# A change to a kernel

A Trainium2 kernel in raw Bass. Each change is traced through the code before it is run; then its result is given, and at the end why.

## The inputs

From the reference program:

~~~python
D_MODEL = 1024
BATCH = 1
SEQ = 256
DEPTH = 2
N_MIXERS = 2
N_HEADS = 16
HEAD_DIM = D_MODEL // N_HEADS
BLOCK_Q = 128
POOL_WINDOWS = (2, 4, 8, 16)
N_POOL_GROUPS = len(POOL_WINDOWS)
POOL_GROUP = D_MODEL // N_POOL_GROUPS
D_FF = 2816
PLE_DIM = 256
EPS = 1e-6
CHUNK = 64
Q_BLOCK = 128
ROPE_THETA = 10000.0
LN_EPS = 1e-5
RMS_EPS = 1e-6
DN_ALPHA = (2 * DEPTH) ** 0.25
DN_BETA = (8 * DEPTH) ** -0.25
N_MLA = (DEPTH + 1) // 2
N_DSA = DEPTH // 2
MLA_HEADS = 8
MLA_NOPE = 128
MLA_ROPE = 64
MLA_V = 128
MLA_Q_RANK = 384
MLA_KV_RANK = 256
MLA_IN = MLA_Q_RANK + MLA_KV_RANK + MLA_ROPE
DSA_HEADS = 8
DSA_HEAD_DIM = D_MODEL // DSA_HEADS
IDX_HEADS = 8
IDX_DIM = 64
DSA_TOPK_MAX = 256
DSA_HD = DSA_HEADS * DSA_HEAD_DIM
DSA_IN = 3 * DSA_HD + IDX_HEADS * IDX_DIM + IDX_DIM + IDX_HEADS
PEER_HEADS = 8
PEER_NKEYS = 128
PEER_EXPERTS = PEER_NKEYS * PEER_NKEYS
PEER_QDIM = 256
PEER_TOPK = 16
PEER_TOK_BLOCK = 128
_drawn_inputs = setup_inputs
def setup_inputs(seed=0):
    out = dict(first_inputs(seed))
    for name, value in second_inputs(seed + 1).items():
        if name != "x":
            out[name + "_2"] = value
    return out
def setup_inputs(seed=0):
    import zlib
    import numpy as np
    out = dict(_drawn_inputs(seed))
    spreads = {}
    factors = {'q_norm': 3.008,
     'k_norm': 3.19,
     'norm_ple': 3.528,
     'mla_q_norm_2': 8.0,
     'mla_kv_norm_2': 8.0}
    for name, (base, spread) in spreads.items():
        noise = np.random.default_rng([zlib.crc32(name.encode()), seed]).standard_normal(out[name].shape)
        drawn = base * np.exp(spread * noise) if base else spread * noise
        out[name] = __import__('jax').numpy.asarray(drawn.astype(out[name].dtype))
    for name, factor in factors.items():
        out[name] = (out[name] * factor).astype(out[name].dtype)
    return out
~~~

## The kernel

This version passes the check below. Parts that the changes do not touch are left out, as marked.

~~~python
import numpy as np
from contextlib import ExitStack, contextmanager
import concourse.bass as bass
from concourse import mybir
F32 = mybir.dt.float32
F32R = mybir.dt.float32r
U32 = mybir.dt.uint32
ALU = mybir.AluOpType
ACT = mybir.ActivationFunctionType
AX_X = mybir.AxisListType.X
P = 128
D = 1024
T = 256
TB = T // P
KD = D // P
# ... lines 16 to 41 left out
ARENA = NK * T
# ... lines 43 to 46 left out
A_FFN = 24576
# ... lines 48 to 96 left out
Q_EARLY = 5
class Tally:
    def __init__(self, eng, start=()):
        self.eng, self.at, self.step, self.i = eng, dict(start), {}, None
    def value(self, sem):
        v = self.at.get(sem.name, 0)
        return v if self.i is None else v + self.step.get(sem.name, 0) * self.i
    def after(self, sem, n=1):
        self.at[sem.name] = self.at.get(sem.name, 0) + n
        return self.value(sem)
    skip = after
    @contextmanager
    def loop(self, turns, steps):
        base = dict(self.at)
        self.step = {s.name: n for s, n in steps}
        with self.eng.Fori(0, turns) as i:
            self.i = i
            yield i
        for name in set(self.at) | set(self.step):
            grew = self.at.get(name, 0) - base.get(name, 0)
            assert grew == self.step.get(name, 0), (name, grew, self.step.get(name, 0))
            self.at[name] = base.get(name, 0) + grew * turns
        self.i, self.step = None, {}
def program(nc, stream, x_in_dram, consts, stickc, poolc, scalec, ropec, lnc, subkeys, out):
    with ExitStack() as ctx:
        base = -(-nc.sbuf_base // 32) * 32
        hots_at = base + 4 * ARENA
        raw_at = hots_at + 4 * 2 * KD * T
        arena = ctx.enter_context(nc.sbuf_tensor("arena", [P, ARENA], F32))
        first_hot = ctx.enter_context(nc.sbuf_tensor("first_hot", [P, HOT, 4, NK], F32))
        second_hot = ctx.enter_context(nc.sbuf_tensor("second_hot", [P, HOT, 4, NK], F32))
        raw = ctx.enter_context(nc.sbuf_tensor("raw", [P, RAW, UNIT], F32))
        def in_place(name, shape, offset):
# ... lines 130 to 135 stand in the diff
        def sb(name, shape, dt=F32):
            return ctx.enter_context(nc.sbuf_tensor(name, shape, dt))
        def sem(name):
            return ctx.enter_context(nc.semaphore(name))
        x = sb("x", [P, TB, D])
        w_hi = sb("w_hi", [P, SPLIT, UNIT], F32R)
        cst = sb("cst", [P, N_CONST])
        zero = sb("zero", [1, P], F32R)
        small = sb("small", [P, 96])
        stats = sb("stats", [P, 48])
        pad = sb("pad", [P, 2048])
        hot = sb("hot", [P, 4, T])
        rank = sb("rank", [P, 112])
        rank_u = sb("rank_u", [P, 80], U32)
        ps = ctx.enter_context(nc.psum_tensor("ps", [P, 8, 512], F32))
        landed = [sem(f"landed{s}") for s in range(RAW)]
        hi_done = sem("hi_done")
        lo_done = sem("lo_done")
        unit_used = sem("unit_used")
        x_in, consts_in, stick_in, pool_in, rope_in, ln_in, subkeys_in = (
            sem(n) for n in ("x_in", "consts_in", "stick_in", "pool_in", "rope_in", "ln_in", "subkeys_in"))
        act_step = sem("act_step")
        dve_step = sem("dve_step")
        pool_step = sem("pool_step")
        pool_past = sem("pool_past")
        x_ready = sem("x_ready")
        stat_ready = sem("stat_ready")
        mean_ready = sem("mean_ready")
        var_ready = sem("var_ready")
        rstd_ready = sem("rstd_ready")
        rows_ready = sem("rows_ready")
        turned = sem("turned")
        turned_hi = sem("turned_hi")
# ... lines 169 to 174 stand in the diff
        h_lo_ready = sem("h_lo_ready")
        z_done = sem("z_done")
        ln_done = sem("ln_done")
        soft_done = sem("soft_done")
        z_used = sem("z_used")
        stay_ready = sem("stay_ready")
        c_done = sem("c_done")
        c_used = sem("c_used")
        w_exp = sem("w_exp")
        w_ready = sem("w_ready")
        o_done = sem("o_done")
        o_hi = sem("o_hi")
        i_done = sem("i_done")
        relu_done = sem("relu_done")
        relu_used = sem("relu_used")
        s_done = sem("s_done")
        s_used = sem("s_used")
        max_ready = sem("max_ready")
        e_done = sem("e_done")
        p_ready = sem("p_ready")
        p_turned = sem("p_turned")
        p_kept = sem("p_kept")
        scores_done = sem("scores_done")
        work_kept = sem("work_kept")
        scores_taken = sem("scores_taken")
        best_ready = sem("best_ready")
        gates_exp = sem("gates_exp")
        ranks_ready = sem("ranks_ready")
        hot_ready = sem("hot_ready")
        hot1_done = sem("hot1_done")
        hot2_done = sem("hot2_done")
        hot3_done = sem("hot3_done")
        gates_done = sem("gates_done")
        gates_used = sem("gates_used")
        eh_hi = sem("eh_hi")
        eh_ready = sem("eh_ready")
        out_done = sem("out_done")
        relay_in = [sem(f"relay_in{s}") for s in range(RELAY_IN)]
        relay_out = [sem(f"relay_out{s}") for s in range(RELAY_OUT)]
        relay_turned = sem("relay_turned")
        query_kept = sem("query_kept")
        score_kept = sem("score_kept")
        index_ready = sem("index_ready")
        row_in = [sem(f"row_in{s}") for s in range(ROW_RING)]
        up_copied = [sem(f"up_copied{s}") for s in range(2)]
        dot_done = sem("dot_done")
        gelu_done = sem("gelu_done")
        weight_ready = sem("weight_ready")
        diag_ready = sem("diag_ready")
        up_used = sem("up_used")
        ident = cst[:, IDENT:IDENT + P]
        iota = cst[:, IOTA:IOTA + P]
        def area(at, n):
            return arena[:, at:at + n]
        def tok(at, n):
            return area(at, TB * n).rearrange("p (b n) -> p b n", b=TB)
        def blk(at, n, w=T):
            return area(at, n * w).rearrange("p (k t) -> p k t", k=n)
        def acc(s, n=D):
            return ps[:, 4 * s:4 * s + 4, :].rearrange("p (b h) c -> p b (h c)", b=TB)[:, :, 0:n]
        diag, sq = tok(A_XN, P), tok(A_SQ, D)
        xT = blk(A_XN, KD)
# ... lines 237 to 242 stand in the diff
        ln_g, ln_b = pad[:, 0:D], pad[:, D:2 * D]
        N_PAIRS = HEADS // 2
        near = pad[:, 0:HOT * 4 * NK].rearrange("p (s n) -> p s n", n=NK)
        both_rows = nc.dram_tensor("both_rows", [NK * NK, 2 * D], F32)
        index = area(E_INDEX, PICKS).bitcast(U32)
        dots, gelus, gates, weights = (hot[:, n, :] for n in range(4))
        diags, row = blk(E_DIAG, DIAG_RING, NK), blk(E_ROWS, ROW_RING, 2 * D)
        def item_units(n):
            u = Q_EARLY + n
            return [] if n % 2 or u >= 2 * H2 else [v for v in (u, u + 1) if v < 2 * H2]
        block = ctx.enter_context(nc.Block())
        @block.sync
        def _(sp):
            sp.dma_start(x[:, :, :], x_in_dram.rearrange("(b p) d -> p b d", b=TB)).then_inc(x_in, 16)
            for u in range(RAW):
                sp.dma_start(raw[:, u, :], stream[u]).then_inc(landed[u], 16)
            with sp.Fori(1, -(-N_MAIN // RAW)) as i:
                for s in range(RAW):
                    sp.wait_ge(unit_used, i * RAW + (s - RAW + 1))
                    sp.dma_start(raw[:, s, :], stream[i * RAW + s]).then_inc(landed[s], 16)
            sp.wait_ge(x_ready, TB * (4 * DEPTH + 2 * DEPTH))
            sp.dma_start(out.rearrange("(b p) d -> p b d", b=TB), x[:, :, :]).then_inc(out_done, 16)
            sp.wait_ge(out_done, 16)
        @block.gpsimd
        def _(pool):
            t = Tally(pool)
            pool.dma_start(cst[:, :], consts).then_inc(consts_in, 16)
            pool.wait_ge(consts_in, 16)
            def power(src, dst, n):
                pool.wait_ge(var_ready, t.after(var_ready))
                pool.tensor_tensor(small[:, dst:dst + n], small[:, src:src + n],
# ... lines 274 to 318 left out
            def stick_breaking():
                m = area(A_STICKC, PAIR).unsqueeze(1).broadcast_to([P, 2, PAIR])
                soft = blk(A_SOFT, 4, PAIR)
# ... lines 322 to 350 left out
            for i in range(DEPTH):
# ... lines 352 to 380 left out
                with t.loop(T // (4 * HOT) - 1, [(gates_done, HOT), (pool_step, 1), (hot1_done, HOT)]) as n:
# ... lines 382 to 395 left out
        def _(act):
            t = Tally(act, {unit_used.name: -SPLIT})
# ... lines 398 to 401 left out
            def split(n=1):
                for _ in range(n):
                    u = units[0]
                    units[0] += 1
                    act.wait_ge(landed[u % RAW], t.after(landed[u % RAW], 16))
                    free = t.after(unit_used)
                    if u >= SPLIT:
                        act.wait_ge(unit_used, free)
                    act.activation(w_hi[:, u % SPLIT, :], raw[:, u % RAW, :], ACT.Copy).then_inc(hi_done, 1)
            def unit_steps(n):
                return [(landed[s], 16 * n // RAW) for s in range(RAW)] + [(unit_used, n)]
# ... lines 413 to 422 left out
            def turned_high(gain=None, banks=4):
                for b in range(banks):
                    act.wait_ge(turned, t.after(turned))
                    if gain is None:
                        ins = act.activation(act_hi[:, 2 * b:2 * b + 2, :], ps[:, 4 + b, :], ACT.Copy)
                    else:
                        for k in (2 * b, 2 * b + 1):
                            ins = act.activation(act_hi[:, k, :], ps[:, 4 + b, (k % 2) * T:(k % 2) * T + T],
                                                 ACT.Copy, scale=cst[:, gain + k:gain + k + 1])
                    ins.then_inc(turned_hi, 1)
            def turned_ln(n):
                for b in range(4):
                    act.wait_ge(turned, t.after(turned))
                    for k in (2 * b, 2 * b + 1):
                        g = G_LN + 2 * KD * n + k
                        ins = act.activation(xT[:, k, :], ps[:, 4 + b, (k % 2) * T:(k % 2) * T + T], ACT.Identity,
                                             scale=cst[:, g:g + 1], bias=cst[:, g + KD:g + KD + 1])
                    step(ins)
                    act.activation(act_hi[:, 2 * b:2 * b + 2, :], xT[:, 2 * b:2 * b + 2, :],
                                   ACT.Copy).then_inc(turned_hi, 1)
            def keep_turned(dst, banks, gain=1.0):
                for n, b in enumerate(banks):
                    act.wait_ge(turned, t.after(turned))
                    act.activation(dst[:, 512 * n:512 * n + 512], ps[:, b, :], ACT.Copy,
                                   scale=gain).then_inc(turned_kept, 1)
            def product_done():
                act.wait_ge(unit_used, t.value(unit_used))
            def keep_acc(dst, s, n=D, func=ACT.Copy):
                product_done()
                for b in range(TB):
                    ins = act.activation(dst[:, b, :], acc(s, n)[:, b, :], func)
                ins.then_inc(acc_kept, 1)
            def norm(g, pending=0, first=False):
                squares(pending, first)
                turned_high(G_NORM + KD * g)
# ... lines 458 to 470 stand in the diff
            def stick_breaking():
                ln = blk(A_LN, 8, PAIR)
                for first in range(0, N_PAIRS, STICK_GROUP):
                    group = range(first, first + STICK_GROUP)
                    for p in group:
                        act.wait_ge(z_done, t.after(z_done))
                        m = ln[:, 2 * (p % 4):2 * (p % 4) + 2, :]
                        step(act.activation(m, ps[:, 2 + 2 * (p % 3):4 + 2 * (p % 3), 0:PAIR], ACT.Abs))
                        ins = act.activation(m, m, ACT.Exp, scale=-1.0)
                    step(ins)
                    for p in group:
                        m = ln[:, 2 * (p % 4):2 * (p % 4) + 2, :]
                        act.activation(m, m, ACT.Ln, bias=cst[:, ONE:ONE + 1]).then_inc(ln_done, 1)
                for p in range(N_PAIRS + 1):
                    if p < N_PAIRS:
                        act.wait_ge(c_used, t.after(c_used))
                        w = logw[:, 2 * p:2 * p + 2, :]
                        act.activation(w, w, ACT.Exp).then_inc(w_exp, 1)
                    if p >= 1:
                        heads_high(p - 1, 4 + (p - 1) % 4)
            def heads_high(k, bank):
                act.wait_ge(o_done, t.after(o_done))
                act.activation(act_hi[:, k, :], ps[:, bank, 0:T], ACT.Copy).then_inc(o_hi, 1)
            def attention(sm_at, pt_at):
                sm, pT = blk(sm_at, H2, PAIR), blk(pt_at, H2, PAIR)
                for n in range(H2 + 2):
                    if n < H2:
                        act.wait_ge(max_ready, t.after(max_ready))
                        for b, (lo, hi) in enumerate(((0, P), (P, PAIR))):
                            ins = act.activation(sm[:, n, lo:hi], sm[:, n, lo:hi], ACT.Exp,
                                                 bias=stats[:, 2 * n + b:2 * n + b + 1],
                                                 accum_out=stats[:, 16 + 2 * n + b:17 + 2 * n + b])
                        ins.then_inc(e_done, 1)
                    if 1 <= n <= H2:
                        act.wait_ge(p_turned, t.after(p_turned))
                        act.activation(pT[:, n - 1, :], ps[:, 4 + (n - 1) % 2, 0:PAIR], ACT.Copy).then_inc(p_kept, 1)
# ... lines 507 to 514 left out
            def gathered():
                used = t.value(unit_used)
                def keep_query(u):
                    act.wait_ge(unit_used, used + u + 1)
                    act.activation(area(E_Q + T * u, T), ps[:, 4 + u % 2, 0:T],
                                   ACT.Copy).then_inc(query_kept, 1)
                def keep_scores(h):
                    act.wait_ge(scores_done, t.after(scores_done))
                    act.activation(area(E_S + 512 * h, 512), ps[:, 6 + h % 2, :], ACT.Copy).then_inc(score_kept, 1)
# ... lines 524 to 532 left out
                def diagonals(g):
                    act.wait_ge(weight_ready, g + 1)
                    for p in range(GROUP * g, GROUP * g + GROUP):
                        if p >= DIAG_RING:
                            act.wait_ge(up_used, p - DIAG_RING + 1)
                        act.activation(diags[:, p % DIAG_RING, :], ident, ACT.Copy,
# ... lines 539 to 597 left out
            for i in range(DEPTH):
# ... lines 599 to 602 left out
                if i == 0:
# ... lines 604 to 606 left out
                    for b in range(TB):
                        ins = act.activation(c_tok[:, b, :], acc(0, 704)[:, b, :], ACT.Copy)
# ... lines 609 to 615 left out
                    for b in range(3):
                        act.wait_ge(turned, t.after(turned))
                        for k in range(2 * b, min(2 * b + 2, 5)):
                            ins = act.activation(act_hi[:, k, :], ps[:, 4 + b, (k % 2) * T:(k % 2) * T + T],
                                                 ACT.Copy, scale=cst[:, G_MLA + k:G_MLA + k + 1])
                        if b == 2:
                            ins = act.activation(area(M_KRT, T), ps[:, 6, T:2 * T], ACT.Copy)
# ... lines 623 to 625 left out
                    for b in range(TB):
                        ins = act.activation(tok(M_QR, 512)[:, b, :], ps[:, b, :], ACT.Copy)
# ... lines 628 to 630 left out
                    for b in range(4):
                        ins = act.activation(area(A_QT + 512 * b, 512), ps[:, 4 + b, :], ACT.Copy)
# ... lines 633 to 635 left out
                    for b in range(4):
                        ins = act.activation(area(A_KT + 512 * b, 512), ps[:, b, :], ACT.Copy)
# ... lines 638 to 642 left out
                else:
                    relu = blk(S_RELU, 2, PAIR)
# ... lines 645 to 656 left out
                    act.activation(area(S_KIT, T), ps[:, 2, 0:T], ACT.Copy).then_inc(turned_kept, 1)
# ... lines 658 to 678 left out
                for n in range(2 * H2):
                    act.wait_ge(unit_used, t.value(unit_used) + 1)
                    act.activation(area(E_Q + T * n, T), ps[:, 4 + n % 4, 0:T], ACT.Copy).then_inc(work_kept, 1)
                    split()
                for r in range(8):
                    act.wait_ge(scores_done, t.after(scores_done))
                    act.activation(area(E_S + 512 * r, 512), ps[:, 4 + r % 4, :], ACT.Copy).then_inc(work_kept, 1)
                def activate(c, j):
                    act.wait_ge(unit_used, t.value(unit_used) + 1)
# ... lines 688 to 691 left out
                with t.loop(NK // turn, [(scores_taken, PAIRS)] + unit_steps(turn)) as n:
# ... lines 693 to 703 left out
                act.activation(hot[:, 0:2, :].rearrange("p a t -> p (a t)"), ps[:, 4, :], ACT.Copy).then_inc(hot_ready, 1)
                act.wait_ge(turned, t.after(turned))
                act.activation(hot[:, 2, :], ps[:, 5, 0:T], ACT.Copy).then_inc(hot_ready, 1)
                act.activation(hot[:, 3, :], ps[:, 5, 0:T], ACT.Copy, scale=-1.0).then_inc(hot_ready, 1)
# ... lines 708 to 725 left out
                with t.loop(T // (4 * HOT) - 1, [(gates_done, HOT), (act_step, HOT), (hot3_done, HOT)]) as n:
# ... lines 727 to 737 left out
                def chunk_high(c, j):
                    act.activation(act_hi[:, j, :], keep[:, bass.ds(c, 1), :].rearrange("p a t -> p (a t)"),
                                   ACT.Copy).then_inc(eh_hi, 1)
                for j in range(RING):
                    chunk_high(j, j)
                with t.loop(NK // TURN, unit_steps(TURN)) as n:
# ... lines 744 to 752 left out
        def _(dve):
# ... lines 754 to 759 left out
            def split(n=1):
                for _ in range(n):
                    u = units[0]
                    units[0] += 1
                    dve.wait_ge(hi_done, t.after(hi_done))
                    dve.tensor_tensor(w_lo[:, u % RAW, :], raw[:, u % RAW, :],
                                      w_hi[:, u % SPLIT, :].bitcast(F32), ALU.subtract).then_inc(lo_done, 1)
            def product_done(pending=0):
                dve.wait_ge(unit_used, t.at[hi_done.name] + pending - SPLIT)
            def variance(b, at, eps):
                dve.wait_ge(stat_ready, t.after(stat_ready))
                dve.tensor_scalar(small[:, b:b + 1], small[:, at + b:at + b + 1], 1.0 / D, eps, ALU.mult,
                                  ALU.add).then_inc(var_ready, 1)
            def turned_low(gain=None):
                for b in range(4):
                    dve.wait_ge(turned_hi, t.after(turned_hi))
                    if gain is None:
                        ins = dve.tensor_tensor(act_lo[:, 2 * b:2 * b + 2, :].rearrange("p k t -> p (k t)"),
                                                ps[:, 4 + b, :],
                                                act_hi[:, 2 * b:2 * b + 2, :].rearrange("p k t -> p (k t)").bitcast(F32),
# ... lines 780 to 783 left out
                    ins.then_inc(act_ready, 1)
            def low_with_gain(k, src, gain):
                return dve.scalar_tensor_tensor(act_lo[:, k, :], src, cst[:, gain + k:gain + k + 1],
                                                act_hi[:, k, :].bitcast(F32), ALU.mult, ALU.subtract)
            def turned_ln():
                for b in range(4):
                    dve.wait_ge(turned_hi, t.after(turned_hi))
                    dve.tensor_tensor(act_lo[:, 2 * b:2 * b + 2, :], xT[:, 2 * b:2 * b + 2, :],
                                      act_hi[:, 2 * b:2 * b + 2, :].bitcast(F32), ALU.subtract).then_inc(act_ready, 1)
            def norm(g, pending=0, late=0):
                for b in range(TB):
                    variance(b, 8, EPS)
                    if b == 0 and pending == 1:
                        split()
                    dve.wait_ge(rstd_ready, t.after(rstd_ready))
                    dve.tensor_scalar(diag[:, b, :], ident, small[:, 16 + b:17 + b], None,
                                      ALU.mult).then_inc(rows_ready, 1)
                    if b < pending and pending > 1:
                        split()
                split(max(0, pending - TB) + late)
                turned_low(G_NORM + KD * g)
            def ffn():
                def relay(n):
                    dve.wait_ge(relay_in[n % RELAY_IN], 16 * (n // RELAY_IN + 1))
                    if n >= RELAY_OUT:
                        dve.wait_ge(relay_out[n % RELAY_OUT], 64 * (n // RELAY_OUT))
                    dve.transpose(area(A_RELAY_OUT + UNIT * (n % RELAY_OUT), UNIT)
                                  .rearrange("p (c k s) -> p c k s", c=4, k=KD),
                                  area(A_RELAY_IN + UNIT * (n % RELAY_IN), UNIT)
                                  .rearrange("p (k c r) -> p c k r", k=KD, c=4)).then_inc(relay_turned, 1)
                def relays(c):
                    for _ in range(RELAY_PLAN[c]):
# ... lines 816 to 825 stand in the diff
                    split(units_after)
                chunk(0)
                relays(0)
                for c in range(1, FC - 1):
                    chunk(c % 2)
                    relays(c)
                chunk(1, 1)
                product_done(1)
                for b in range(TB):
                    dve.scalar_tensor_tensor(x[:, b, :], acc(0)[:, b, :], 0.5, x[:, b, :], ALU.mult,
                                             ALU.add).then_inc(x_ready, 1)
            def head_norm(rows, scale, eps):
                dve.wait_ge(acc_kept, t.after(acc_kept))
                flat = rows.rearrange("p b n -> p (b n)")
                sqf = sq.rearrange("p b n -> p (b n)")
                step(dve.tensor_tensor(sqf, flat, flat, ALU.mult))
                split()
                step(dve.tensor_reduce(small[:, 32:64], sqf.rearrange("p (h d) -> p h d", d=HD), AX_X, ALU.add))
                dve.tensor_scalar(small[:, 32:64], small[:, 32:64], scale, eps, ALU.mult,
                                  ALU.add).then_inc(var_ready, 1)
                split(4)
                dve.wait_ge(rstd_ready, t.after(rstd_ready))
                heads = flat.rearrange("p (h d) -> p h d", d=HD)
                dve.tensor_tensor(heads, heads, small[:, 64:96].unsqueeze(2).broadcast_to([P, 32, HD]),
                                  ALU.mult).then_inc(rows_ready, 1)
                split(KD - 5)
            def heads_low(k, bank):
                dve.wait_ge(o_hi, t.after(o_hi))
                dve.tensor_tensor(act_lo[:, k, :], ps[:, bank, 0:T], act_hi[:, k, :].bitcast(F32),
                                  ALU.subtract).then_inc(act_ready, 1)
            def stick_breaking():
                ln, soft = blk(A_LN, 8, PAIR), blk(A_SOFT, 4, PAIR)
# ... lines 858 to 862 left out
                for p in range(N_PAIRS):
# ... lines 864 to 868 left out
                    dve.scalar_tensor_tensor(soft[:, s, :], z, 0.0, ln[:, r, :], ALU.max,
                                             ALU.add).then_inc(soft_done, 1)
# ... lines 871 to 878 left out
            def rope(dst, src, ra, rb, at, half):
# ... lines 880 to 889 left out
                dve.tensor_tensor(dst[:, :, :, 0:half], a1, b1, ALU.subtract)
                return dve.tensor_tensor(dst[:, :, :, half:2 * half], a2, b2, ALU.add)
# ... lines 892 to 894 left out
            def attention(sm_at, mask, scale):
                sm = blk(sm_at, H2, PAIR)
                parts = ((0, P), (P, PAIR))
                for n in range(H2 + 3):
                    if n < H2:
                        dve.wait_ge(s_done, t.after(s_done))
                        ins = dve.scalar_tensor_tensor(sm[:, n, :], ps[:, n % 4, 0:PAIR], scale, mask,
                                                       ALU.mult, ALU.add)
# ... lines 903 to 918 left out
            def layer_norm(rows=False):
# ... lines 920 to 923 left out
                for b in range(TB):
                    step(dve.scalar_tensor_tensor(x[:, b, :], x[:, b, :], ALPHA, acc(0)[:, b, :], ALU.mult,
                                                  ALU.add, accum_out=small[:, 8 + b:9 + b]))
# ... lines 927 to 929 left out
                for b in range(TB):
# ... lines 931 to 934 left out
                    dve.tensor_scalar(x[:, b, :], x[:, b, :], small[:, 12 + b:13 + b], small[:, 16 + b:17 + b],
                                      ALU.add, ALU.mult).then_inc(rows_ready, 1)
            def finish_x():
                dve.wait_ge(ln_in, t.after(ln_in, 16))
                for b in range(TB):
                    xb = x[:, b, :]
                    step(dve.tensor_tensor(xb, xb, ln_g, ALU.mult))
                    dve.tensor_tensor(xb, xb, ln_b, ALU.add).then_inc(x_ready, 1)
            step(dve.memset(zero[:, :].bitcast(F32), 0.0))
            dve.wait_ge(consts_in, 16)
            for i in range(DEPTH):
# ... lines 946 to 948 left out
                if i == 0:
# ... lines 950 to 956 left out
                    for b in range(TB):
                        dve.tensor_tensor(x[:, b, :], acc(0)[:, b, :], x[:, b, :], ALU.add).then_inc(x_ready, 1)
                else:
# ... lines 960 to 964 left out
                    for b in range(TB):
                        step(dve.tensor_tensor(sq[:, b, :], acc(0)[:, b, :], area(A_SCALE, D), ALU.mult))
                        dve.tensor_tensor(x[:, b, :], sq[:, b, :], x[:, b, :], ALU.add).then_inc(x_ready, 1)
# ... lines 968 to 973 left out
                for b in range(TB):
                    step(dve.tensor_tensor(sq[:, b, :], acc(1)[:, b, :], sigma[:, b, :], ALU.mult))
                    dve.tensor_tensor(x[:, b, :], sq[:, b, :], x[:, b, :], ALU.add).then_inc(x_ready, 1)
            split(3)
            for i in range(DEPTH):
# ... lines 979 to 983 left out
                if i == 0:
# ... lines 985 to 995 left out
                    dve.tensor_scalar(small[:, 0:2], small[:, 8:10], 1.0 / Q_RANK, EPS, ALU.mult, ALU.add)
                    dve.tensor_scalar(small[:, 2:4], small[:, 10:12], 1.0 / KV_RANK, EPS, ALU.mult,
                                      ALU.add).then_inc(var_ready, 1)
# ... lines 999 to 1018 left out
                else:
# ... lines 1020 to 1036 left out
                    relu, score = blk(S_RELU, 2, PAIR), area(S_IDX, PAIR)
                    def index_score(heads):
                        for h in heads:
                            dve.wait_ge(relu_done, t.after(relu_done))
                            for b, (lo, hi) in enumerate(((0, P), (P, PAIR))):
# ... lines 1042 to 1045 left out
                                else:
                                    ins = dve.scalar_tensor_tensor(score[:, lo:hi], r, w, score[:, lo:hi],
                                                                   ALU.mult, ALU.add)
# ... lines 1049 to 1056 left out
                    step(dve.tensor_tensor(work, score, area(S_ROPE + 128, PAIR), ALU.add))
# ... lines 1058 to 1103 left out
                def second8_at(n):
# ... lines 1105 to 1108 left out
                    step(dve.tensor_tensor(grid(ca), col16(val[:, 0:16]), row16(val[:, 16:32]), ALU.add))
# ... lines 1110 to 1121 left out
                def decode(n):
# ... lines 1123 to 1128 left out
                    step(dve.tensor_reduce(pad[:, X_I1:X_I1 + 2 * T].rearrange("p (f t) -> p f t", f=2)
                                           [:, :, bass.ds(n * K16, K16)],
                                           eq.rearrange("p (f k) a -> p f k a", f=2), AX_X, ALU.add))
                def rows_gathered():
# ... lines 1133 to 1154 left out
                    def decode(n):
# ... lines 1156 to 1162 left out
                        step(dve.tensor_reduce(key.rearrange("p (f k) -> p f k", f=2),
                                               eq.rearrange("p (f k) a -> p f k a", f=2), AX_X, ALU.add))
                        dve.scalar_tensor_tensor(index[:, K16 * n:K16 * n + K16], key[:, K16:2 * K16], float(NK),
                                                 key[:, 0:K16], ALU.mult, ALU.add).then_inc(index_ready, 1)
# ... lines 1167 to 1219 left out
                with t.loop(NK // (PAIRS * SPREAD), [(hi_done, PAIRS * SPREAD), (scores_taken, PAIRS),
# ... lines 1221 to 1234 left out
                step(dve.tensor_reduce(small[:, 48:64], g3, AX_X, ALU.add))
# ... lines 1236 to 1256 left out
                with t.loop(T // (4 * HOT) - 1, [(gates_done, HOT)]) as n:
# ... lines 1258 to 1263 left out
                def chunk_low(c, j):
                    dve.wait_ge(eh_hi, t.after(eh_hi))
                    dve.tensor_tensor(act_lo[:, j, :], keep[:, bass.ds(c, 1), :].rearrange("p a t -> p (a t)"),
                                      act_hi[:, j, :].bitcast(F32), ALU.subtract).then_inc(eh_ready, 1)
                for j in range(RING):
                    chunk_low(j, j)
                with t.loop(NK // TURN, [(hi_done, TURN), (eh_hi, TURN)]) as n:
# ... lines 1271 to 1280 left out
        def _(pe):
# ... lines 1282 to 1287 left out
            def mm3(dst, lhs, rhs, first, last, **kw):
                pe.matmul(dst, lhs[0], rhs[0], start=first, stop=False, **kw)
                pe.matmul(dst, lhs[0], rhs[1], start=False, stop=False, **kw)
                return pe.matmul(dst, lhs[1], rhs[0], start=False, stop=last, **kw)
            def w(s, lo, n):
                return w_hi[:, s % SPLIT, lo:lo + n], w_lo[:, s % RAW, lo:lo + n]
            def a(k, lo=0, n=T):
                return act_hi[:, k, lo:lo + n], act_lo[:, k, lo:lo + n]
            def rows(set_, n_units, n=D, fresh=True, at=0, then={}):
                for k in range(n_units):
                    if fresh and k % 2 == 0:
                        pe.wait_ge(act_ready, t.after(act_ready))
                    s = unit()
                    for b in range(TB):
                        lhs = a(at + k, P * b, P)
                        for lo in range(0, n, 512):
                            m = min(512, n - lo)
                            ins = mm3(ps[:, 4 * set_ + 2 * b + lo // 512, 0:m], lhs, w(s, lo, m), k == 0,
                                      k == n_units - 1)
                    ins.then_inc(unit_used, 1)
                    if k in then:
                        then[k]()
            def turn(blocks, bank):
                for n, src in enumerate(blocks):
                    for b in range(TB):
                        ins = pe.transpose(ps[:, bank, T * n + P * b:T * n + P * b + P], src[:, b, :], ident)
                ins.then_inc(turned, 1)
            def turn_rows(src, banks):
                for n, bank in enumerate(banks):
                    turn([src[:, :, P * k:P * k + P] for k in (2 * n, 2 * n + 1)], bank)
            def turn_x(product=False):
                for b in range(TB):
                    pe.wait_ge(rows_ready, t.after(rows_ready))
                    for k in range(KD):
                        dst = ps[:, 4 + k // 2, T * (k % 2) + P * b:T * (k % 2) + P * b + P]
                        src = x[:, b, P * k:P * k + P]
                        if product:
                            ins = pe.matmul(dst, src, diag[:, b, :], start=True, stop=True)
                        else:
                            ins = pe.transpose(dst, src, ident)
                        if b == TB - 1 and k % 2:
                            ins.then_inc(turned, 1)
            def norm():
                turn_x(True)
            def open_acc():
                for b in range(4):
# ... lines 1334 to 1349 stand in the diff
                    for b in range(TB):
                        lhs = h_hi[:, s, P * b:P * b + P], h_lo[:, s, P * b:P * b + P]
                        for half in range(2):
                            ins = mm3(ps[:, 2 * b + half, :], lhs, w(slot, 512 * half, 512), False, last,
                                      skip_group_check=True)
                    ins.then_inc(unit_used, 1)
                gate_up(0, True)
                open_acc()
                with t.loop(5, [(lo_done, 12), (h_lo_ready, 4)]):
                    for j in range(4):
                        gate_up((j + 1) % 2)
                        down(j % 2)
                gate_up(1)
                down(0)
                down(1, True)
            def stick_breaking():
                mask_tri = area(A_STICKC + PAIR, P)
                ones = area(A_STICKC + PAIR + P, P)
                pe.wait_ge(turned_kept, t.after(turned_kept, 8))
                pe.wait_ge(stick_in, 16)
                def scores(p):
                    if p >= 3:
                        pe.wait_ge(z_used, t.after(z_used))
                    for h in range(2):
                        z, r = ps[:, 2 + 2 * (p % 3) + h, :], slice(64 * h, 64 * h + 64)
                        pe.matmul(z[:, 0:T], kT[r, p, 0:P], qT[r, p, 0:T], start=True, stop=True)
                        ins = pe.matmul(z[:, T:PAIR], kT[r, p, P:T], qT[r, p, P:T], start=True, stop=True)
                    ins.then_inc(z_done, 1)
                for p in range(3):
                    scores(p)
                for p in range(N_PAIRS):
                    if p + 3 < N_PAIRS:
# ... lines 1382 to 1403 left out
            def attention(sm_at, pt_at, terms):
                sm, pT = blk(sm_at, H2, PAIR), blk(pt_at, H2, PAIR)
# ... lines 1406 to 1441 left out
            for i in range(DEPTH):
# ... lines 1443 to 1445 left out
                if i == 0:
                    rows(0, KD)
                    rows(1, KD, fresh=False)
                    pe.wait_ge(acc_kept, t.after(acc_kept))
                    rows(0, KD, fresh=False)
# ... lines 1451 to 1457 left out
                    rows(0, KD, fresh=False)
                else:
# ... lines 1460 to 1463 left out
                    for bank in range(4):
                        for n in range(2):
                            c = slice(P * (2 * bank + n), P * (2 * bank + n) + P)
                            dst = ps[:, 4 + bank, T * n:T * n + T]
                            pe.matmul(dst, q_tok[:, 0, c], mats[:, bank, 0, :], start=True, stop=False)
                            ins = pe.matmul(dst[:, P:T], q_tok[:, 1, c], mats[:, bank, 1, P:T], start=False,
# ... lines 1470 to 1473 left out
                    for b in range(TB):
                        for g in range(4):
                            dst = ps[:, 2 * b + g // 2, T * (g % 2):T * (g % 2) + T]
                            mm3(dst, a(2 * g, P * b, P), w(s0, T * g, T), True, False)
                            ins = mm3(dst, a(2 * g + 1, P * b, P), w(s1, T * g, T), False, True)
                    ins.then_inc(unit_used, 2)
# ... lines 1480 to 1484 left out
                for n, s in enumerate((s0, s1)):
                    for b in range(TB):
                        lhs = w(sp_, T * n + P * b, P)
                        for half in range(2):
                            ins = mm3(ps[:, 4 + 2 * b + half, :], lhs, w(s, 512 * half, 512), n == 0, n == 1)
                ins.then_inc(unit_used, 3)
                t.skip(acc_kept)
            t.skip(x_ready, TB * (4 * DEPTH - 1))
            for i in range(DEPTH):
# ... lines 1494 to 1498 left out
                if i == 0:
# ... lines 1500 to 1507 left out
                    for b in range(TB):
                        mm3(ps[:, b, :], a(0, P * b, P), w(s, 0, 512), True, False)
                        ins = mm3(ps[:, b, :], a(1, P * b, P), w(s, 512, 512), False, False)
                    ins.then_inc(unit_used, 1)
                    s = unit()
                    for b in range(TB):
                        ins = mm3(ps[:, b, :], a(2, P * b, P), w(s, 0, 512), False, True)
                    ins.then_inc(unit_used, 1)
                    def head_features(first_bank, depth, at):
                        for n in range(H2 * depth):
                            if n % 8 == 0:
                                if n:
                                    ins.then_inc(unit_used, 1)
                                s = unit()
                            h, r = divmod(n, depth)
                            ins = mm3(ps[:, first_bank + h // 2, T * (h % 2):T * (h % 2) + T],
                                      w(s, P * (n % 8), P), a(at + r), r == 0, r == depth - 1)
                        ins.then_inc(unit_used, 1)
# ... lines 1526 to 1529 left out
                    rows(1, 2, fresh=False, at=3)
# ... lines 1531 to 1535 left out
                    qrT, krT = blk(M_QRT, 4), area(M_KRT, T)
# ... lines 1537 to 1540 left out
                else:
                    qiT, kiT = blk(S_IT, 4), area(S_KIT, T)
# ... lines 1543 to 1560 left out
                    rows(1, KD, fresh=False, then={3: turn_indexer})
                    pe.wait_ge(turned_kept, t.after(turned_kept, 3))
                    rows(0, KD, fresh=False, then={3: first_logits, 5: lambda: logits(range(4, H2))})
                    pe.wait_ge(relu_done, t.after(relu_done, 4))
                    rows(1, KD, fresh=False)
# ... lines 1566 to 1573 left out
                rows(0, KD, fresh=False)
                turn_x()
                def expert_features(bank, fresh=False):
                    s = unit()
                    for k in range(KD):
                        if fresh and k % 2 == 0:
                            pe.wait_ge(act_ready, t.after(act_ready))
                        ins = mm3(ps[:, 4 + bank, 0:T], w(s, P * k, P), a(k), k == 0, k == KD - 1)
                    ins.then_inc(unit_used, 1)
                def rows_gathered():
                    queries, keys = blk(E_Q, 16), blk(E_SK, 16, NK)
                    def query(u):
# ... lines 1586 to 1588 left out
                        for k in range(KD):
                            if u == 0 and k % 2 == 0:
                                pe.wait_ge(act_ready, t.after(act_ready))
                            ins = mm3(ps[:, 4 + u % 2, 0:T], w(s, P * k, P), a(k), k == 0,
                                      k == KD - 1)
                        ins.then_inc(unit_used, 1)
# ... lines 1595 to 1640 left out
                queries, keys = blk(E_Q, 16), blk(E_SK, 16, NK)
# ... lines 1642 to 1649 left out
                with t.loop(NK // TURN, [(lo_done, TURN), (work_kept, TURN)]):
# ... lines 1651 to 1671 left out
                with t.loop(T // (4 * HOT) - 1, [(hot1_done, HOT), (hot2_done, HOT), (hot3_done, HOT),
# ... lines 1673 to 1678 left out
                def expert_down(j, last=False):
                    pe.wait_ge(eh_ready, t.after(eh_ready))
                    s = unit()
                    for b in range(TB):
                        for half in range(2):
                            ins = mm3(ps[:, 2 * b + half, :], a(j, P * b, P), w(s, 512 * half, 512), False, last,
                                      skip_group_check=True)
                    ins.then_inc(unit_used, 1)
                with t.loop(NK // TURN, [(lo_done, TURN), (eh_ready, TURN)]):
# ... lines 1688 to 1822 left out
~~~

## The check

Each version is built for the chip and then run in the instruction-level simulator with its race detector on. The run must end, and the outputs must be finite and agree with the reference within bounds. A version can fail by a data race, a semaphore race, a deadlock, NaN or inf, wrong values, a read of memory that it has not written, or a refusal by the build. The simulator fills memory that was never written with NaN and refuses most reads of bytes that still belong to an earlier tile.

## Change 1, to the kernel above

~~~diff
--- before.py
+++ after.py
@@ -130,6 +130,7 @@
             return nc.alloc_sbuf_tensor_at(name, shape, F32R, offset=offset)
         act_hi = in_place("act_hi", [P, KD, T], hots_at)
         act_lo = in_place("act_lo", [P, KD, T], hots_at + 4 * KD * T)
+        act_both = in_place("act_both", [P, 2, KD, T], hots_at)
         w_lo = in_place("w_lo", [P, RAW, UNIT], raw_at)
         h_hi = in_place("h_hi", [P, 2, T], base + 4 * (A_FFN + 4 * T))
         h_lo = in_place("h_lo", [P, 2, T], base + 4 * (A_FFN + 6 * T))
@@ -169,6 +170,8 @@
         act_ready = sem("act_ready")
         turned_kept = sem("turned_kept")
         acc_kept = sem("acc_kept")
+        low_kept = sem("low_kept")
+        sum_ready = sem("sum_ready")
         silu_done = sem("silu_done")
         h_ready = sem("h_ready")
         h_hi_ready = sem("h_hi_ready")
@@ -237,6 +240,7 @@
         q_tok, k_tok, v_tok = tok(A_Q, D), tok(A_K, D), tok(A_V, D)
         qT, kT = blk(A_QT, KD), blk(A_KT, KD)
         silu, prod = blk(A_FFN, 2), blk(A_FFN + 2 * T, 2)
+        gate_up_sum, gate_up_low = blk(A_FFN + 8 * T, 2, 2 * T), blk(A_FFN + 12 * T, 2, 2 * T)
         keep = arena[:, :].rearrange("p (c t) -> p c t", t=T)
         stay, logw = blk(A_STAY, HEADS, PAIR), blk(A_LOGW, HEADS, PAIR)
         sigma = tok(A_Q, D)
@@ -458,13 +462,16 @@
             def ffn():
                 def chunk(s, units_after=1):
                     act.wait_ge(unit_used, t.value(unit_used) + units_after)
-                    act.activation(silu[:, s, :], ps[:, 4 + s, 0:T], ACT.Silu).then_inc(silu_done, 1)
+                    act.activation(gate_up_low[:, s, :].rearrange("p (n t) -> p n t", n=2),
+                                   ps[:, 4 + 2 * s:6 + 2 * s, T:2 * T], ACT.Copy).then_inc(low_kept, 1)
+                    act.wait_ge(sum_ready, t.after(sum_ready))
+                    act.activation(silu[:, s, :], gate_up_sum[:, s, 0:T], ACT.Silu).then_inc(silu_done, 1)
                     split()
                     act.wait_ge(h_ready, t.after(h_ready))
                     act.activation(h_hi[:, s, :], prod[:, s, :], ACT.Copy).then_inc(h_hi_ready, 1)
                     split(2)
                 chunk(0, 2)
-                with t.loop(5, [(h_ready, 4)] + unit_steps(12)):
+                with t.loop(5, [(h_ready, 4), (sum_ready, 4)] + unit_steps(12)):
                     for j in range(4):
                         chunk((j + 1) % 2)
                 chunk(1)
@@ -816,10 +823,15 @@
                         relay(relayed[0])
                         relayed[0] += 1
                 def chunk(s, units_after=2):
+                    dve.wait_ge(low_kept, t.after(low_kept))
+                    dve.tensor_tensor(gate_up_sum[:, s, :].rearrange("p (n t) -> p n t", n=2),
+                                      ps[:, 4 + 2 * s:6 + 2 * s, 0:T],
+                                      gate_up_low[:, s, :].rearrange("p (n t) -> p n t", n=2),
+                                      ALU.add).then_inc(sum_ready, 1)
+                    split()
                     dve.wait_ge(silu_done, t.after(silu_done))
-                    dve.tensor_tensor(prod[:, s, :], silu[:, s, :], ps[:, 4 + s, T:2 * T],
+                    dve.tensor_tensor(prod[:, s, :], silu[:, s, :], gate_up_sum[:, s, T:2 * T],
                                       ALU.mult).then_inc(h_ready, 1)
-                    split()
                     dve.wait_ge(h_hi_ready, t.after(h_hi_ready))
                     dve.tensor_tensor(h_lo[:, s, :], prod[:, s, :], h_hi[:, s, :].bitcast(F32),
                                       ALU.subtract).then_inc(h_lo_ready, 1)
@@ -1334,16 +1346,20 @@
                     pe.matmul(ps[:, b, :], zero[0:1, :], zero[0:1, :].unsqueeze(1).broadcast_to([1, 4, P]),
                               start=True, stop=False, skip_group_check=True)
             def ffn():
-                def features(dst, fresh=False):
+                def features(bank, fresh=False):
                     s = unit()
                     for k in range(KD):
                         if fresh and k % 2 == 0:
                             pe.wait_ge(act_ready, t.after(act_ready))
-                        ins = mm3(dst, w(s, P * k, P), a(k), k == 0, k == KD - 1)
+                        high, low = w(s, P * k, P)
+                        pe.matmul(ps[:, bank, :], high, act_both[:, :, k, :], start=k == 0, stop=k == KD - 1,
+                                  skip_group_check=True)
+                        ins = pe.matmul(ps[:, bank, T:2 * T], low, act_hi[:, k, :], start=False, stop=k == KD - 1,
+                                        skip_group_check=True)
                     return ins
                 def gate_up(s, fresh=False):
-                    features(ps[:, 4 + s, 0:T], fresh).then_inc(unit_used, 1)
-                    features(ps[:, 4 + s, T:2 * T]).then_inc(unit_used, 1)
+                    features(4 + 2 * s, fresh).then_inc(unit_used, 1)
+                    features(5 + 2 * s).then_inc(unit_used, 1)
                 def down(s, last=False):
                     pe.wait_ge(h_lo_ready, t.after(h_lo_ready))
                     slot = unit()
~~~

### Trace

1. The hunks, in diff order.
 - `act_both`, [P, 2, KD, T] F32R, at `hots_at`: a third name over `act_hi` and `act_lo`.
 - Two semaphores, `low_kept` and `sum_ready`.
 - `gate_up_sum` at A_FFN+8T and `gate_up_low` at A_FFN+12T, each [P, 2, 2T].
 - ACT `chunk`: copies the upper halves of banks 4+2s and 5+2s, waits for `sum_ready`, then takes Silu from SBUF. The loop steps gain `(sum_ready, 4)`.
 - DVE `chunk`: waits for `low_kept`, adds the lower halves, then runs `split()` ahead of the `silu_done` wait. The product reads SBUF.
 - PE `features`: takes a bank number and issues one 512-column matmul and one 256-column matmul per k. `gate_up` uses banks 4+2s and 5+2s.

2. Alias geometry. `act_hi` holds KD*T = 2048 words per partition (8192 bytes) from `hots_at`, and `act_lo` starts at `hots_at + 4 * KD * T`, the next byte. `act_both[:, 0, k, :]` is therefore `act_hi[:, k, :]`, and index 1 is `act_lo[:, k, :]`. `raw_at = hots_at + 4 * 2 * KD * T` confirms that both halves fit before `raw`. Are the bytes written before the read? For k=0 the PE waits on `act_ready`, which `turned_low` raises after writing `act_lo[:, 0:2]`; that write followed `turned_hi` for `act_hi[:, 0:2]`. Each even k takes the next increment, so all eight k are covered. Would an F32R read under another name or dtype be refused? `zero` is F32R, written by a memset through `bitcast(F32)` and read by matmuls as F32R, so a producer-dtype rule does not block that memset and its reads.

3. Matmul operands. The stationary operand is w_hi [P, 128]. The moving operand is [P, 2, 256] = 512 columns, the limit the Trainium skill's TensorE page gives for the moving operand, and the output is 512 fp32 = one 2 KiB bank. Both are legal.

4. Accumulation. At k=0 the high matmul has `start=True`, which clears the bank's bits, overwrites all 512 columns and sets the bits. The low matmul at k=0 has start=False onto T:2T, whose bits are set, so it adds. For k=1..7 both add. The `stop` on the k=7 high matmul precedes the low one; the PSUM page says last_mm has no effect, and `skip_group_check=True` is given on both. Result: columns 0:T hold hi·hi, and T:2T hold hi·lo + lo·hi. Their sum is the old three terms, in another order.

5. Banks at the start of ffn. The norm leaves its transposes in banks 4 to 7. `features(4, True)` writes bank 4 only after the first `act_ready`, when ACT and DVE have both read it. Bank 5 is written after all four `act_ready` waits, and so are 6 and 7. `open_acc` and `down` use banks 0 to 3, so nothing overlaps.

6. Does the ACT wait cover both banks? Units run g0 u0 | g1 u1 d0 | g2 u2 d1 and so on. With N0 units used before ffn, `chunk(0, 2)` waits for N0+2 if ACT's tally stands at N0. Each chunk adds 3 splits, so chunk c waits for N0+3c+1, and u_c is unit 2+3(c-1)+2 = 3c+1. For c=1 this is 4; for c=21 it is 64. The old DVE product read the up half with only `silu_done` behind it, so this wait already had to include the up unit. Both banks are complete when ACT copies.

7. Bank reuse. `gate_up(0)` for chunk 2 follows `down(0)`, whose `h_lo_ready` wait comes from DVE after chunk 0's `h_hi_ready`. Behind that lie `h_ready`, `silu_done`, `sum_ready` and `low_kept`, so ACT's copy and DVE's add have both completed. ACT and DVE never read one bank at once, because DVE waits for `low_kept`; meanwhile the PE works in the other pair of banks or in 0 to 3. The middle trips repeat this. After chunk 21, banks 6 and 7 are read before `down(1, True)`, and the next norm's transposes wait on `rows_ready`.

8. Can the moved DVE `split()` deadlock? It now stands before the product, and ACT's `split(2)` stands after its `h_ready` wait. If DVE's first split in a chunk needed one of those two units, both would stop. Count back from the end: ffn uses 66 units (22 gates, 22 ups, 22 downs). `product_done(1)` must mean N0+66, so DVE's `hi_done` count there is N0+SPLIT+65. DVE splits 21*3 + 2 = 65 times in ffn, so it enters with N0+SPLIT. ACT enters with the same number, since its tally is N0 with offset -SPLIT. Chunk c's first DVE split thus takes the unit of ACT's first split in chunk c, which sits after Silu and before the `h_ready` wait.

9. Can that ACT split depend on the delayed product? Its `unit_used` wait is tally+1, already met by the chunk's opening wait. In the old order too, ACT ran this split before `h_hi`, so anything it needs is independent of chunk c's `down`. The order is `sum_ready`, Silu, ACT split, `hi_done`, DVE split, product, `h_ready`. No cycle.

10. Counters. ACT waits on `sum_ready` once per chunk: one, then 4 per loop turn for 5 turns, then one, 22 in all; the step list matches, so the Tally assertion holds. DVE's Python chunks wait on `low_kept` 22 times per ffn, against ACT's 22 increments. Each semaphore has one producer engine, and each increment is consumed before the next one.

11. SBUF reuse. `gate_up_low[s]` is overwritten two chunks later, after ACT has waited on that chunk's `sum_ready`. `gate_up_sum[s]` is rewritten by DVE after it has waited on `silu_done`, and after its own product, which `h_hi_ready` proves complete. DVE's read of the sum's T:2T is its own earlier write; `silu_done` descends from `sum_ready`, so completion is established. `silu[s]` keeps its `h_ready` guard.

12. Operand rules. The ACT copy reads [P, 2, 256] from PSUM into [P, 2, 256] fp32 SBUF. The DVE add has one PSUM input and one SBUF input. The product's inputs are both SBUF, all from partition 0.

13. Arena placement. The old FFN area ends at 24576 + 2048 = 26624. The new blocks end at 24576 + 4096 = 28672, inside ARENA = 128*256 = 32768. Do relay rings or prefetched constants live in 26624..28672 during ffn? `A_RELAY_IN`, `A_RELAY_OUT`, `A_STICKC` and the rest are defined in left-out lines, so this cannot be closed, and no printed line shows a clash.

14. Weighing. Bank use, accumulation, counters and the moved split all close. The riskiest new access is the pair of arena blocks at A_FFN+8T to +16T, bounded only by ARENA in the printed lines. The riskiest ordering is the DVE split ahead of the product, closed by ACT's `split()` standing before `act.wait_ge(h_ready, ...)`. The forecast is that the version passes, with the unseen arena map as the main doubt.

Verdict before the run: it passes the check (chance of passing: 77 in 100).

### Result

The version read memory that it had not written, or went out of bounds.

~~~text
RuntimeError: Attempt to read data for sbuf tensor act_both_51 (id: 12) accessed memory that's potentially conflicting with
  - act_hi_49 (line 130, 
~~~

## Trying a fix

Step 2 raised this question and answered it wrongly. The message refuses a read through `act_both` because its bytes were last written as `act_hi`, another tensor allocated at `hots_at`. The `zero` precedent changes dtype, not tensor. `act_hi` and `act_lo` must become views of `act_both`; the cut message names only `act_hi`.

~~~diff
--- before.py
+++ after.py
@@ -129,7 +129,6 @@
         def in_place(name, shape, offset):
             return nc.alloc_sbuf_tensor_at(name, shape, F32R, offset=offset)
-        act_hi = in_place("act_hi", [P, KD, T], hots_at)
-        act_lo = in_place("act_lo", [P, KD, T], hots_at + 4 * KD * T)
         act_both = in_place("act_both", [P, 2, KD, T], hots_at)
+        act_hi, act_lo = act_both[:, 0, :, :], act_both[:, 1, :, :]
         w_lo = in_place("w_lo", [P, RAW, UNIT], raw_at)
         h_hi = in_place("h_hi", [P, 2, T], base + 4 * (A_FFN + 4 * T))
~~~

The writers of both halves and the 512-column matmul then name one tensor at unchanged addresses, so the read finds bytes owned by its own tensor. Printed uses only slice, rearrange or bitcast the halves, which views allow. A left-out use that needs a tensor handle would fail. The larger doubt is the unseen arena map: relay buffers or prefetched constants may share the new blocks above A_FFN+8T, a clash the first refusal could have hidden. Chance of passing: 70 in 100.

The patched version passed the check.

The run confirms that one allocation with two views ends the refusal, and the patched version was not run on a chip. Addresses, instructions and waits are as before, so the patch only quiets the check while the program does the same. Nothing of the change is given up: the 512-column matmul stays. The forecast's clash above A_FFN+8T was a guess at left-out lines, and none appeared in this run. No other printed place needs mending.

## Why change 1 failed

The rule that decides the case comes from the check, as the message and the repair bear out: for most reads, this matmul's among them, bytes must be read through the allocation that last wrote them, even when another allocation covers the same address.

The kernel before the change already stacks `act_hi` over the hot buffers and `w_lo` over `raw`. The printed code protects these because each read uses the name of its last writer: `w_lo` is written by the DVE split and read as `w_lo`.

Only the checker objects: the bytes are the same ones, and PE waits on `act_ready` at k = 0, 2, 4 and 6 of the first `features`. The failing version was not run on a chip.

The trace in hindsight. Step 2 computed the overlap correctly, then asked who wrote the bytes at those addresses instead of who wrote them under the name `act_both`. No printed line of the failing version writes `act_both`. The bitcast on `zero`, by which the step closed the question, is a view of one allocation.

Three printed things gave the evidence: `in_place` calls `nc.alloc_sbuf_tensor_at` each time, every printed write goes through the two old names, and the check refuses most reads of bytes that still belong to an earlier tile.

Step 14 ranked arena placement as the riskiest access; the run stopped elsewhere. The unit counts in steps 6 and 8 hold on recount.

To carry over. When a change adds a separately allocated alias over live SBUF tensors, check for each read that the last write went through that same allocation; for most reads equal addresses and correct waits do not satisfy this simulator, while slices of one allocation do.
